# A change to a kernel

A Trainium2 kernel in Tile. Each change is traced through the code before it is run; then its result is given, and at the end why.

## The inputs

From the reference program:

~~~python
D_MODEL = 1024
BATCH = 1
SEQ = 128
DEPTH = 1
DEC_BATCH = 1
DEC_SEQ = 512
PAST_LEN = 128
GRID_W = 64
EPS = 1e-6
CONV_W = 3
N_BRANCH = 4
D_A = 256
H_B = 4
DK_B = 64
DV_B = 64
DQK_B = H_B * DK_B
D_B = H_B * DV_B
HGRN_CHUNK = 32
H_C = 4
HD_C = 64
D_C = H_C * HD_C
NA_ROWS = 8
NA_COLS = 16
NA_QCB = NA_COLS
NA_KCB = 2 * NA_COLS
G_D = 4
D_D = 256
CHUNK_D = 128
D_FF = 2816
IN_SIZES = (D_A, D_A, D_A, DQK_B, DQK_B, DQK_B, D_B, D_B, D_C, D_C, D_C, D_D, D_D)
W_IN = sum(IN_SIZES)
IN_SPLITS = tuple(int(s) for s in np.cumsum(IN_SIZES)[:-1])
kernel_name = 'hybrid_gated_mixers_diffusion_step'
_drawn_inputs = setup_inputs
def setup_inputs(seed: int = 0) -> dict:
    key = jax.random.key(seed)
    ks = jax.random.split(key, 32)
    f32 = jnp.float32
    D = D_MODEL
    def nrm(i, shape, scale):
        return jax.random.normal(ks[i], shape, f32) * scale
    return {
        'x_prompt': nrm(0, (BATCH, SEQ, D), 1.0),
        'x_sample': nrm(1, (DEC_BATCH, DEC_SEQ, D), 1.0),
        'cache_k': nrm(2, (DEC_BATCH, DEPTH, H_C, PAST_LEN, HD_C), 1.0),
        'cache_v': nrm(3, (DEC_BATCH, DEPTH, H_C, PAST_LEN, HD_C), 1.0),
        'state_hgrn': nrm(4, (DEC_BATCH, DEPTH, 2, H_B, DK_B, DV_B), 0.5),
        'c': nrm(5, (DEC_BATCH, D), 1.0),
        'c_ctx': nrm(6, (D,), 1.0),
        'norm1_g': 1.0 + nrm(7, (DEPTH, D), 0.05),
        'norm2_g': 1.0 + nrm(8, (DEPTH, D), 0.05),
        'w_ada': nrm(9, (DEPTH, D, 6 * D), 0.5 * D ** -0.5),
        'b_ada': nrm(10, (DEPTH, 6 * D), 0.01),
        'w_in': nrm(11, (DEPTH, D, W_IN), D ** -0.5),
        'conv_a_w': nrm(12, (DEPTH, CONV_W, D_A), CONV_W ** -0.5),
        'conv_a_b': nrm(13, (DEPTH, D_A), 0.01),
        'hgrn_lb': nrm(14, (DEPTH, 2, DQK_B), 0.5),
        'hgrn_norm_g': 1.0 + nrm(15, (DEPTH, D_B), 0.05),
        'na_rpb': nrm(16, (DEPTH, H_C, 2 * NA_ROWS - 1, 2 * NA_COLS - 1), 0.1),
        'gmlp_norm_g': 1.0 + nrm(17, (DEPTH, D_D), 0.05),
        'gmlp_ws': nrm(18, (DEPTH, G_D, CHUNK_D, CHUNK_D), CHUNK_D ** -0.5),
        'gmlp_b': 1.0 + nrm(19, (DEPTH, G_D, CHUNK_D), 0.05),
        'w_br_a': nrm(20, (DEPTH, D_A, D), D_A ** -0.5),
        'w_br_b': nrm(21, (DEPTH, D_B, D), D_B ** -0.5),
        'w_br_c': nrm(22, (DEPTH, D_C, D), D_C ** -0.5),
        'w_br_d': nrm(23, (DEPTH, D_D, D), D_D ** -0.5),
        'w_gate': nrm(24, (DEPTH, D, N_BRANCH * D), D ** -0.5),
        'b_gate': nrm(25, (DEPTH, N_BRANCH * D), 0.01),
        'w_o': nrm(26, (DEPTH, D, D), D ** -0.5),
        'w_up': nrm(27, (DEPTH, D, 2 * D_FF), D ** -0.5),
        'ffn_conv_w': nrm(28, (DEPTH, CONV_W, 2 * D_FF), CONV_W ** -0.5),
        'ffn_conv_b': nrm(29, (DEPTH, 2 * D_FF), 0.01),
        'w_down': nrm(30, (DEPTH, D_FF, D), D_FF ** -0.5),
        'final_norm_g': 1.0 + nrm(31, (D,), 0.05),
    }
def setup_inputs(seed=0):
    import zlib
    import numpy as np
    out = dict(_drawn_inputs(seed))
    spreads = {}
    factors = {'cache_k': 5.01,
     'cache_v': 4.28,
     'state_hgrn': 8.0,
     'norm2_g': 3.999,
     'b_ada': 3.288,
     'conv_a_b': 47.643,
     'hgrn_norm_g': 8.0,
     'na_rpb': 64.0,
     'gmlp_norm_g': 6.602,
     'gmlp_b': 6.509,
     'b_gate': 8.0,
     'ffn_conv_b': 8.0}
    for name, (base, spread) in spreads.items():
        noise = np.random.default_rng([zlib.crc32(name.encode()), seed]).standard_normal(out[name].shape)
        drawn = base * np.exp(spread * noise) if base else spread * noise
        out[name] = __import__('jax').numpy.asarray(drawn.astype(out[name].dtype))
    for name, factor in factors.items():
        out[name] = (out[name] * factor).astype(out[name].dtype)
    return out
~~~

## The kernel

This version passes the check below. Parts that the changes do not touch are left out, as marked.

~~~python
from contextlib import ExitStack
import numpy as np
import concourse.bass as bass
import concourse.tile as tile
from concourse import mybir
from concourse._compat import with_exitstack
F32 = mybir.dt.float32
F32R = mybir.dt.float32r
U8 = mybir.dt.uint8
AF = mybir.ActivationFunctionType
ALU = mybir.AluOpType
AX = mybir.AxisListType
P = 128
HD = [4, 5, 2.1, 7, 4.4, 1.4, 1.5, 5, 2.0, 2, 11]
NE = [lambda p, v: p, lambda p, v: v]
OUTS = 1
NPAIR = 22
BRIDGE = 4
LORD = "w0 1 5 w1 w2 2 6 3 7"
SPL = 0
WARM = [80, 120]
XP = ()
XE = ()
T = 640
TS = 512
HC = 320
D = 1024
EPS = 1e-6
DFF = 2816
NFF = DFF // P
OFF = dict(ax=0, ab=256, ac=512, q=768, ff=1024, fb=1280, i=1536, g=1792,
           cq=2048, ck=2304, cv=2560, du=2816, dv=3072)
SECTIONS = ["ff", "fb", "q", "i", "g", "dv", "du", "ck", "cq", "cv", "ac", "ax", "ab"]
C_C, C_BADA, C_N1, C_N2 = 0, 16, 64, 72
C_CAW, C_CAB, C_LB, C_HN, C_GN, C_BG = 80, 86, 88, 92, 94, 96
PREV = [(0, 320, 1), (320, 511, 321), (512, 639, 513)]
NEXT = [(1, 320, 0), (320, 512, 319), (513, 640, 512)]
@with_exitstack
def tile_step(ctx: ExitStack, tc: tile.TileContext, a: dict, outs: list, dbg=None):
    nc = tc.nc
    y_prompt, y_sample, o_ck, o_cv, o_st = outs
    PSUM = bass.MemoryType.PSUM
    const = ctx.enter_context(tc.tile_pool(name="const", bufs=1))
    big = ctx.enter_context(tc.tile_pool(name="big", bufs=1))
    wp = ctx.enter_context(tc.tile_pool(name="wp", bufs=3))
    rp = ctx.enter_context(tc.tile_pool(name="rp", bufs=3))
    gp = ctx.enter_context(tc.tile_pool(name="gp", bufs=4))
    dram = ctx.enter_context(tc.tile_pool(name="dram", bufs=1, space=bass.MemoryType.DRAM))
    sp = ctx.enter_context(tc.tile_pool(name="sp", bufs=2))
    psg = ctx.enter_context(tc.tile_pool(name="psg", bufs=2, space=PSUM))
    psm = ctx.enter_context(tc.tile_pool(name="psm", bufs=4, space=PSUM))
# ... lines 52 to 54 left out
    def pe(us):
        now[0] += us
    def step(j):
        try:
            j[0] = now[0] + (next(j[1]) or 0.0) * j[2]
        except StopIteration:
            jobs.remove(j)
    def tick(us):
        now[0] += us
        if busy[0]:
            return
        busy[0] = True
        for j in list(jobs):
            if j[0] <= now[0]:
                step(j)
        busy[0] = False
    def start(gen, delay=0.0, slack=1.0):
        jobs.append([now[0] + delay, gen, slack])
    def drain(done):
        busy[0] = True
        while not done():
            assert jobs
            for j in list(jobs):
                step(j)
            now[0] += 1.0
        busy[0] = False
    cnt = [0]
    def nm(s):
        cnt[0] += 1
        return f"{s}_{cnt[0]}"
    def region(tag, shape, dt=F32):
        return big.tile(shape, dt, tag=tag, name=nm(tag))
    def pm():
        return psm.tile([P, 512], F32, tag="m", name=nm("m"))
    def pg():
        return psg.tile([P, 2, 512], F32, tag="g", name=nm("g"))
    fixed = [False]
    class Ordered:
        def __init__(self, eng):
            self.eng = eng
        def __getattr__(self, name):
            f = getattr(self.eng, name)
            def call(*args, **kw):
                r = f(*args, **kw)
                return tc.keep_in_program_order(r) if fixed[0] else r
            return call
    ten, vec, pool, act, mm = nc.tensor, nc.vector, nc.gpsimd, nc.scalar.activation, nc.tensor.matmul
    ovec, opool, oact = Ordered(nc.vector), Ordered(nc.gpsimd), Ordered(nc.scalar).activation
    def dump(name, ap):
        if dbg is not None and name in dbg:
            nc.sync.dma_start(dbg[name], ap)
    cst = const.tile([P, 160], F32, name="cst")
    ident, id32 = cst[:, 0:P], cst[:, P:160]
    p1 = const.tile([P, P], F32, name="p1t")
    ones = const.tile([P, 32], F32, name="ones")
    onesr = const.tile([P, P], F32R, name="onesr")
    vec.memset(ones, 1.0)
    vec.tensor_copy(onesr.rearrange("p (a b) -> p a b", a=4), ones.unsqueeze(1).to_broadcast([P, 4, 32]))
    heads = const.tile([P, 2], F32, name="heads")
# ... lines 114 to 116 left out
    neghalf = const.tile([P, 20], F32, name="neghalf")
    vec.memset(neghalf, -0.5)
    def load_ada(j, tag):
        r = region(tag, [P, 8, 256])
        nc.sync.dma_start(r, a["w_ada"][j])
        return r
    warm = const.tile([P, 64], mybir.dt.bfloat16, name="warm")
    vec.memset(warm, 0.0)
    wps = pm()
    def warm_up(n):
        for i in range(n):
            mm(wps[0:64, 0:64], warm, warm, start=True, stop=True)
    warm_up(WARM[0])
    xreg0 = region("X0", [P, 2560])
    xreg1 = region("X1", [P, 2560])
    xreg2 = region("F", [P, 2560])
    xt = [xreg0[:, 0:1024], xreg0[:, 1024:2048], xreg1[:, 0:1024], xreg1[:, 1024:2048],
# ... lines 134 to 144 left out
    scv = const.tile([P, 8, 32], F32, name="scv")
    pool.memset(scv, 0.0)
    bada1 = const.tile([P, 48], F32, name="bada1")
    vec.tensor_scalar(bada1, p1[:, C_BADA:C_BADA + 48], 1.0, None, ALU.add)
    dss = const.tile([P, 8], F32, name="dss")
    modt = const.tile([P, 48, 2], F32, name="modt")
    def modulate(f, x):
        if f // 8 in (0, 3):
            vec.tensor_scalar(modt[:, f, :], x, p1[:, C_BADA + f:C_BADA + f + 1], None, ALU.add)
        else:
            ng = (C_N1 if f // 8 == 1 else C_N2) + f % 8
            vec.tensor_scalar(modt[:, f, :], x, bada1[:, f:f + 1], p1[:, ng:ng + 1], ALU.add, ALU.mult)
    def ada_job(j, raw):
        m = pm()
        for k in range(8):
            g = k % 4
            mm(m[32 * g:32 * g + 32, 0:256], scv[:, k, :], raw[:, k, :],
               start=(k < 4), stop=(k >= 4), tile_position=(0, 32 * g))
        pe(1.0)
        ad = gp.tile([P, 256], F32, tag="gt", name=nm("ad"))
# ... lines 165 to 168 left out
        for h in range(2):
            ten.transpose(m2[:, h * P:(h + 1) * P], ad[:, h * P:(h + 1) * P], ident)
        pe(0.25)
        red = sp.tile([P, 2, 2], F32, tag="red", name=nm("red"))
        vec.tensor_reduce(red, m2[:, 0:256].rearrange("p (h g v) -> p h v g", h=2, g=4)[:, :, 0:2, :],
                          AX.X, ALU.add)
        for h in range(2):
            modulate(j * 2 + h, red[:, h, :])
        yield 0
    grows = {}
    gcol = const.tile([P, 2, 2, 8], F32, name="gcol")
    growd = dram.tile([2, 16, P], F32, name="growd")
    def ada_cols(fs, tag="S0"):
        cr = region(tag, [P, 2, D])
        cf = cr.rearrange("p v c -> p (v c)")
        nc.sync.dma_start(cf, a["cc"].rearrange("v c -> (v c)").partition_broadcast(P))
        act(cf, cf, AF.Silu)
        for f in fs:
            raw = region("H", [P, D])
            junk = gp.tile([P, D], mybir.dt.bfloat16, tag="gt", name=nm("junk"))
            nc.sync.dma_start(raw, a["w_adt"][f - 16])
            yield HD[4]
            ar = sp.tile([P, 2], F32, tag="red", name=nm("ar"))
            for v in range(2):
                vec.scalar_tensor_tensor(raw if v else junk, raw, 1.0, cr[:, v], ALU.mult, ALU.mult,
                                         accum_out=ar[:, v:v + 1])
                yield HD[5]
            if f // 8 in (2, 5):
                vec.tensor_scalar(gcol[:, f // 8 // 5, :, f % 8], ar, p1[:, C_BADA + f:C_BADA + f + 1],
                                  None, ALU.add)
                if f % 8 == 7:
                    gain_rows(f // 8 // 5)
            else:
                modulate(f, ar)
        R["ada%d" % f] = True
    def gain_rows(i):
        m = pm()
        ten.transpose(m[0:16, 0:P], gcol[:, i].rearrange("p v f -> p (v f)"), ident)
        pe(0.11)
        g = sp.tile([16, P], F32, tag="gr", name=nm("gr"), bufs=1)
        act(g, m[0:16, 0:P], AF.Copy)
        nc.sync.dma_start(growd[i], g)
    def gain_load(i, tag):
        g = region(tag, [P, 2, D])
        nc.sync.dma_start(g.rearrange("p v c -> p (v c)"),
                          growd[i].rearrange("f c -> (f c)").partition_broadcast(P))
        return g
    def rstd(out, ss, n, inv):
        vec.tensor_scalar(out, ss, inv, EPS, ALU.mult, ALU.add)
        pool.tensor_tensor(out, out, neghalf[:, 0:n], ALU.pow)
    st1 = const.tile([P, 16], F32, name="st1")
    xT = [region("MG0", [P, 4, T]), region("MG1", [P, 4, T])]
    def x_norm(t):
        junk = wp.tile([P, 2, 512], F32, tag="w", name=nm("junk"))
        jf = junk.rearrange("p a b -> p (a b)")
        if t % 2 == 0:
            act(jf, xt[t], AF.Square, accum_out=st1[:, t:t + 1])
        else:
            vec.scalar_tensor_tensor(jf, xt[t], 1.0, xt[t], ALU.mult, ALU.mult,
                                     accum_out=st1[:, t:t + 1])
        rstd(st1[:, 8 + t:9 + t], st1[:, t:t + 1], 1, 1.0 / D)
        (pool if t in XP else vec).tensor_scalar(xt[t], xt[t], st1[:, 8 + t:9 + t], 0.0, ALU.mult, ALU.add)
    def x_turn(t):
        for h in range(2):
            m = pm()
            for k in range(4):
                ten.transpose(m[:, k * 128:(k + 1) * 128],
                              xt[t][:, (h * 4 + k) * 128:(h * 4 + k + 1) * 128], ident)
            dst = xT[h][:, :, t * P:(t + 1) * P]
            src = m.rearrange("p (k c) -> p k c", k=4)
            if h == 0 or t in XE:
                act(dst, src, AF.Copy)
            else:
                vec.tensor_copy(dst, src)
    def nxt(gens):
        for g in gens:
            next(g, None)
    def pair_jobs(p_):
        return [ada_job(j, ada0[j]) for j in (p_, p_ + 4)]
# ... lines 248 to 262 left out
    nxt(js)
    def wsplit(raw, w):
        n = 1
        act(w[0], raw, AF.Copy)
        vec.tensor_tensor(w[1], raw, w[0].bitcast(F32), ALU.subtract)
    def feat(src, kt=8):
        raw = rp.tile([P, kt, P], F32, tag="raw", name=nm("raw"))
        nc.sync.dma_start(raw, src)
        def prep(parts=False, tag=None):
            if tag is None:
                w = wp.tile([P, 2, kt, P], F32R, tag="w", name=nm("w"))
            else:
                w = region(tag, [P, 2, kt, P], F32R)
            act(w[:, 0], raw, AF.Copy)
            low = lambda: vec.tensor_tensor(w[:, 1], raw, w[:, 0].bitcast(F32), ALU.subtract)
            if parts:
                return w, low
            low()
            return w
        return prep
    def rows(src, nk, nc_, tag=None, dma=False):
        raw = rp.tile([P, nk, nc_], F32, tag="raw", name=nm("raw"))
        nc.sync.dma_start(raw, src)
        def prep():
            if tag is None:
                w = wp.tile([P, 2, nk, nc_], F32R, tag="w", name=nm("w"))
            else:
                w = big.tile([P, 2, nk, nc_], F32R, tag=tag, name=nm("w"))
            if dma:
                act(w[:, 0], raw, AF.Copy)
                low_dma(w[:, 1].rearrange("p a b -> p (a b)"), raw.rearrange("p a b -> p (a b)"))
            else:
                wsplit(raw, (w[:, 0], w[:, 1]))
            return w
        return prep
    def gemm(ps, w, k0, kt, rh, rl):
        for c in range(2):
            gemm_half(ps[:, c, 0:HC], c, w, k0, range(kt), kt, rh, rl)
    def gemm_half(o, c, w, k0, ks, kt, rh, rl, ticks=True):
        s = slice(c * HC, (c + 1) * HC)
        for k in ks:
            for i, (h, r) in enumerate(((0, rh), (0, rl), (1, rh))):
                mm(o, w[:, h, k0 + k, :], r(k)[:, s],
                   start=(k == 0 and i == 0), stop=(k == kt - 1 and i == 2))
            if ticks:
                tick(0.41)
            else:
                pe(0.41)
    def xhk(k):
        return xh[:, k, :]
    def xlk(k):
        return xl[k // 4][:, k % 4, :]
    def c2(ap):
        return ap.rearrange("p (c t) -> p c t", c=2)
    R = {}
    def need(tag, key, shape, dt=F32):
        if key not in R:
            R[key] = region(tag, shape, dt)
        return R[key]
    def evac_in(sec, n, ps):
        psv = None if isinstance(ps, list) else ps[:, :, 0:HC]
        if sec in ("ff", "fb"):
            d = 0 if sec == "ff" else 1
            ff = need("A", "FF", [P, 2, 2, T])
            kk = need("B", "KK", [P, 2, 2, T])
            if psv is None:
                for c in range(2):
# ... lines 330 to 339 left out
        elif sec == "q":
            dd = need("D", "HD", [P, 2560])
            act(c2(dd[:, n * T:(n + 1) * T]), psv, AF.Silu)
        elif sec == "g":
            o = need("MG1", "HO", [P, 2560])
            act(c2(o[:, 1280 + n * T:1280 + (n + 1) * T]), psv, AF.Silu)
        elif sec == "du":
            x0 = need("X0", "DX0", [P, 2560])
            act(c2(x0[:, n * T:(n + 1) * T]), psv, AF.Copy)
        elif sec in ("ac", "ax", "ab"):
            if (sec, n) == ("ac", 0):
                drain(lambda: "hgrn_out" in R)
            y = need("MG0", "YA", [P, 2, 2, T])
            if sec == "ac":
                act(c2(y[:, 0, n]), psv, AF.Copy)
                return
            if sec == "ab":
                drain(lambda: "conv" in R)
            x = y[:, 0 if sec == "ax" else 1, n]
            vec.tensor_tensor(c2(x), psv, c2(x), ALU.mult)
            if (sec, n) == ("ab", 1):
                R["ya"] = split_y("A", y[:, 1].rearrange("p n t -> p (n t)"))
        elif sec in ("ck", "cq", "cv"):
            if sec == "cv":
                dst = need("G", "CG", [P, 1280])[:, n * T:(n + 1) * T]
            else:
                f = need("F", "CF", [P, 2560])
                o = 0 if sec == "ck" else 1280
                dst = f[:, o + n * T:o + (n + 1) * T]
            sc = 0.125 if sec == "cq" else 1.0
            cg, cw = (4, 16) if sec == "cq" else (8, 8)
            dv = dst[:, 0:TS].rearrange("p (g r c) -> p r g c", g=cg, r=8)
            for (b, r0, r1) in ((0, 0, 5), (1, 5, 8)):
                src = ps[:, b, 0:(r1 - r0) * 64].rearrange("p (r g c) -> p r g c", g=cg, c=cw)
                act(dv[:, r0:r1], src, AF.Copy, scale=sc)
            act(dst[:, TS:T], ps[:, 1, 192:320], AF.Copy, scale=sc)
    def hgrn():
        ff, kk, hd = R["FF"], R["KK"], R["HD"]
        he = need("E", "HE", [P, 2560])
        qq = region("C", [P, 2, 2, T])
        at = region("MG0", [P, 2, 10, P])
        sq = hd[:, 0:1280]
        ksum = hd[:, 1280:2560]
        vt = he[:, 1280:2560]
        f2 = lambda x: x.rearrange("p n t -> p (n t)")
        pool.tensor_tensor(ksum, f2(kk[:, 0]), f2(kk[:, 1]), ALU.add)
        vec.tensor_tensor(f2(qq[:, 0]), sq, f2(ff[:, 1]), ALU.mult)
        vec.tensor_tensor(f2(qq[:, 1]), sq, f2(ff[:, 0]), ALU.mult)
        yield 1
        def along(x):
            m = pm()
            mv = m[:, 0:20].rearrange("p (r i) -> p i r", r=2)
            for i in range(10):
                mm(mv[:, i, :], x[:, i * P:(i + 1) * P], heads, start=True, stop=True)
                pe(0.22)
                yield 0.5
            return m
        pool.tensor_tensor(ksum, ksum, sq, ALU.mult)
        near = he[:, 0:1280]
        n2, q2 = near.rearrange("p (n j) -> p j n", j=2), lambda d: f2(qq[:, d]).rearrange("p (n j) -> p j n", j=2)
        k2 = lambda d: f2(kk[:, d]).rearrange("p (n j) -> p j n", j=2)
        yield HD[9]
        for j in range(2):
            NE[j](pool, vec).tensor_tensor(n2[:, j], k2(j)[:, j], q2(1 - j)[:, 1 - j], ALU.mult)
        dm = yield from along(ksum)
        near_at = hd[:, 1280:1920].rearrange("p (r i t) -> p r i t", r=2, i=10)
        nat = near_at.rearrange("p r i t -> p (r i) t")
        bc = lambda m: m[:, 0:20].unsqueeze(2).to_broadcast([P, 20, 32])
        vec.tensor_tensor(nat, bc(dm), id32.unsqueeze(1).to_broadcast([P, 20, 32]), ALU.mult)
        def blk(x, B):
            return x.rearrange("p n t -> p (n t)").rearrange("p (n j i) -> p n j i", j=2, i=B)
        def keys(l):
            B = 1 << l
            kl = (he if l % 2 == 0 else hd)[:, 0:1280]
            klv = kl.rearrange("p (n j i) -> p n j i", j=2, i=B)
            pool.tensor_copy(klv[:, :, 0, :], blk(kk[:, 0], B)[:, :, 0, :])
            act(klv[:, :, 1, :], blk(kk[:, 1], B)[:, :, 1, :], AF.Copy)
            return kl
        yield HD[0]
        tot = sp.tile([P, 2, 2, 5], F32, tag="tot", name=nm("tot"), bufs=1)
        for l in range(7):
            B = 1 << l
# ... lines 422 to 428 left out
            W = 64 if l == 6 else 32
# ... lines 430 to 460 left out
            for i, (dst, mul) in enumerate(ups):
                vec.tensor_tensor(dst, dst, mul.to_broadcast([P, nb, B]), ALU.mult)
                if i == 1 and l < 6:
                    kl = keys(l + 1)
            fa = ff.rearrange("p d n t -> p (d n t)").rearrange("p (n j i) -> p n j i", j=2, i=B)
# ... lines 466 to 475 left out
        stt = sp.tile([P, 2, 2, 64], F32, tag="stt", name=nm("stt"), bufs=1)
        def kt_load(d, t, slot):
            m = pm()
            for pr in range(2):
                ten.transpose(m[:, pr * P:(pr + 1) * P], kk[:, d, pr, t * P:(t + 1) * P], ident)
            pe(0.22)
            kt = hd[:, slot * 256:slot * 256 + 256]
            act(kt, m[:, 0:256], AF.Copy)
# ... lines 484 to 518 left out
        ss = sp.tile([P, 20], F32, tag="hss", name=nm("hss"), bufs=1)
# ... lines 520 to 557 left out
    def split_y(tag, y):
        w = region(tag, [P, 2, 2, T], F32R)
        wf = w.rearrange("p h k t -> p h (k t)")
        act(wf[:, 0], y, AF.Copy)
        vec.tensor_tensor(wf[:, 1], y, wf[:, 0].bitcast(F32), ALU.subtract)
        return w
# ... lines 564 to 607 left out
    def attn():
# ... lines 609 to 659 left out
        ast = sp.tile([P, 48], F32, tag="ast", name=nm("ast"), bufs=1)
# ... lines 661 to 698 left out
        def s1(u):
# ... lines 700 to 704 left out
            for hh_ in range(2):
                if n == 0 and pr == 1:
                    nc.sync.dma_start(eb[hh_], a["rpbe"][pr * 2 + hh_])
                pool.tensor_tensor(btt[:, hh_, 0:256], eb[hh_][:, mg * 64:mg * 64 + 256],
# ... lines 709 to 720 left out
            for hh_ in range(2):
# ... lines 722 to 724 left out
                vec.tensor_reduce(st[:, 0:1], s_, AX.X, ALU.max, negate=True)
                act(s_, s_, AF.Exp, bias=st[:, 0:1], accum_out=st[:, 1:2])
        def s2(u):
            pr, n, hh_ = units_[u]
            s_ = sps4[u % 4]
            st = ast[:, 12 + (u % 4) * 3:15 + (u % 4) * 3]
            vec.reciprocal(st[:, 2:3], st[:, 1:2])
            vec.tensor_scalar(s_, s_, st[:, 2:3], None, ALU.mult)
            m = pm()
            for j in range(3):
                ten.transpose(m[:, j * P:(j + 1) * P], s_[:, j * P:(j + 1) * P], ident)
            pe(0.33)
            vec.tensor_copy(ptt[u % 3], m[:, 0:384])
# ... lines 738 to 757 left out
        s1(0)
        yield 2 * HD[2]
        for u in range(0, 16, 2):
            if u < 14:
                s1(u + 2)
                yield HD[6]
            for i in range(2):
                s2(u + i)
                yield 1.2
            s3(u)
            yield HD[8]
        R["yc"] = yc
    ld, rd = {}, {}
    units = []
    def plain(ld, cp):
        units.append((ld, lambda pr: pr(), cp))
    SLACK = {"q": 1.3, "du": 1.4, "ax": 1.0, "cv": 1.1}
    starts = {"q": hgrn, "du": gmlp, "ax": conva, "cv": attn}
    def in_tile(sec, n, w):
        ps = pg()
        gemm(ps, w, 0, 8, xhk, xlk)
        evac_in(sec, n, ps)
        if n == 1:
            R[sec + "_done"] = True
        if n == 1 and sec in starts:
            start(starts[sec](), 1.5, SLACK[sec])
            if sec == "q":
                start(ada_cols(range(16, 40)), HD[7])
    def tok_tile(sec, kh, w):
        if kh == 0:
            g0, g1 = pg(), pg()
            R[sec + "_ps"] = [g0[:, 0, :], g0[:, 1, :], g1[:, 0, :], g1[:, 1, :], pm()]
            if sec == "i":
                dst = need("E", "HE", [P, 2560])[:, 1280:2560]
            else:
                dst = region("X1", [P, 2560])
                R["DX1"] = dst
            R[sec + "_dst"] = dst
        dst = R[sec + "_dst"]
        for t in range(5):
            o = R[sec + "_ps"][t][:, 0:256]
            for k in range(4):
                ts = slice(t * P, (t + 1) * P)
                kx = kh * 4 + k
                for i, (x, h) in enumerate(((xhk, 0), (xlk, 0), (xhk, 1))):
                    mm(o, x(kx)[:, ts], w[:, h, k, :], start=(kx == 0 and i == 0), stop=(kx == 7 and i == 2))
                tick(0.33)
            if kh == 1:
                v = dst[:, t * 256:(t + 1) * 256]
                act(v, o, AF.Copy)
                if sec == "dv":
                    act(dst[:, 1280 + t * 256:1280 + (t + 1) * 256], v, AF.Square,
                        accum_out=dss[:, t:t + 1])
        if kh == 1:
            R[sec + "_done"] = True
    TOK = ["i", "dv"]
    for s in SECTIONS:
        for n in range(2):
            if s in TOK:
                plain(lambda s=s, n=n: rows(a["w_tok"][TOK.index(s), n], 4, 256),
                      lambda w, s=s, n=n: tok_tile(s, n, w))
            else:
                plain(lambda s=s, n=n: feat(a["w_in"][OFF[s] // P + n]),
                      lambda w, s=s, n=n: in_tile(s, n, w))
    hdr = dram.tile([2, P, 4, T], F32, name="hdr")
    BR = ["d", "a", "b", "c"]
    GI = dict(a=0, b=1, c=2, d=3)
    PAIRS = [(bi, n) for bi in range(1, 4) for n in range(4)]
    GPAIR = len(PAIRS)
    ycd = dram.tile([P, 2, 2, T], F32, name="ycd")
    merged = []
    MHT = ["E", "A", "B", "D"]
    mh = []
    def gate_tile(bi, n, w):
# ... lines 832 to 836 left out
        gt = gp.tile([P, T], F32, tag="gt", name=nm("gt"))
        gc = C_BG + GI[br] * 8 + n
        act(c2(gt), ps[:, :, 0:HC], AF.Sigmoid, bias=p1[:, gc:gc + 1])
        if n == 0:
            drain(lambda: "y" + br in R and "hgrn_done" in R)
        if bi == 0 and n % 4 == 0:
            merged.append(region("MG%d" % (n // 4), [P, 4, T]))
        y = R["y" + br]
        pb = pg()
        gemm(pb, w, 8, 2, lambda k: y[:, 0, k, :], lambda k: y[:, 1, k, :])
        mg = merged[n // 4][:, n % 4, :]
        pbv = pb[:, :, 0:HC]
# ... lines 849 to 864 left out
            def ld_(bi=bi, n=n, br=br):
                return feat(a["w_gate"][GI[br] * 8 + n], 10)
            def cp(w, bi=bi, n=n):
                gate_tile(bi, n, w)
            plain(ld_, cp)
    gx, gw = {}, {}
    def g_operands():
        while "yc" not in R:
            yield 1
        nc.sync.dma_start(ycd, R["yc"].bitcast(F32))
# ... lines 875 to 879 left out
        (a11, a12), (a21, a22) = [[x[:, h] for h in range(2)] for x in f]
        ops = {i: region(t, [P, 2, 4, HC], F32R) for i, t in ((6, "X0"), (5, "X1"), (7, "F"))}
        gx["x"] = {i: (x[:, 0], x[:, 1]) for i, x in ops.items()}
        for i, h, c in ((1, 0, 0), (2, 1, 0), (4, 1, 1), (3, 0, 1)):
# ... lines 884 to 898 left out
    def g_split(i, x):
        h, l = gx["x"][i]
        act(h, x, AF.Copy)
        vec.tensor_tensor(l, x, h.bitcast(F32), ALU.subtract)
    def gp_id(p_):
        return PAIRS[p_]
    def gp_load(p_):
        bi, n = gp_id(p_)
        r = [rp.tile([P, 10, P], F32, tag="raw", name=nm("raw"))]
        r.append(region("G", [P, 10, P]) if p_ % 2 else rp.tile([P, 10, P], F32, tag="raw", name=nm("raw")))
        for h in range(2):
            nc.sync.dma_start(r[h], a["w_gp"][GI[BR[bi]] * 4 + n, h])
        return r
    def gunit(p_, i):
        if p_ % 2 == 0:
            return wp.tile([P, 5, 4, P], F32R, tag="w", name=nm("w"))
        return region("CBD"[i], [P, 5, 4, P], F32R)
    def blocks(r):
        return [x[:, 4 * i:4 * i + 4] for x in r for i in range(2)]
    def low(w, x, h):
        ovec.tensor_tensor(w, x, h.bitcast(F32), ALU.subtract)
    def g_a(p_, r):
        w = gw[p_, "A"] = gunit(p_, 0)
        x = r[0][:, 0:8].rearrange("p (i k) c -> p i k c", i=2)
        oact(w[:, 0:2], x, AF.Copy)
        low(w[:, 2:4], x, w[:, 0:2])
        if "H" not in gx:
            gx["H"] = region("H", [P, 2, 4, P], F32R)
        gw[p_, "br"] = [w[:, 4], gx["H"][:, p_ % 2]]
        for b, x in zip(gw[p_, "br"], r):
            oact(b[:, 0:2], x[:, 8:10], AF.Copy)
            low(b[:, 2:4], x[:, 8:10], b[:, 0:2])
    def g_sums(p_, r):
        if "S" not in gx:
            gx["S"] = region("S0", [P, 4, 4, P])
        s = gx["S"]
        b11, b21, b22, b12 = blocks(r)
        ovec.tensor_tensor(s[:, 0], b11, b12, ALU.add)
        ovec.tensor_tensor(s[:, 1], s[:, 0], b22, ALU.add)
        ovec.tensor_tensor(s[:, 2], b12, b22, ALU.add)
        ovec.tensor_tensor(s[:, 3], s[:, 1], b21, ALU.add)
    def g_b(p_):
        s = gx["S"]
        b, c = gw[p_, "B"], gw[p_, "C"] = gunit(p_, 1), gunit(p_, 2)
        oact(b[:, 0:2], s[:, 0:2], AF.Copy)
        oact(b[:, 4], s[:, 2], AF.Copy)
        low(b[:, 2:4], s[:, 0:2], b[:, 0:2])
        low(c[:, 4], s[:, 2], b[:, 4])
    def g_c(p_, r):
        c = gw[p_, "C"]
        for i, x in enumerate((gx["S"][:, 3], r[1][:, 0:4])):
            oact(c[:, i], x, AF.Copy)
            low(c[:, 2 + i], x, c[:, i])
    PROD = {1: ("A", 0, 2), 2: ("A", 1, 3), 5: ("B", 0, 2), 6: ("B", 1, 3), 7: ("B", 4, 4),
            4: ("C", 0, 2), 3: ("C", 1, 3)}
    def gprod(o, p_, i, first):
        u, ih, il = PROD[i]
        wh = gw[p_, u][:, ih]
        wl = gw[p_, "C" if i == 7 else u][:, il]
        xh_, xl_ = gx["x"][i]
        for k in range(4):
            for j, (w, x) in enumerate(((wh, xh_), (wh, xl_), (wl, xh_))):
                mm(o, w[:, k, :], x[:, k, :], start=(first and k == 0 and j == 0),
                   stop=(k == 3 and j == 2), skip_group_check=True)
            tick(0.44)
    def g_branch(p_, i):
        y = R["y" + BR[gp_id(p_)[0]]]
        w = gw[p_, "br"][i]
        pb = pg()
        for c in range(2):
            s = slice(c * HC, (c + 1) * HC)
            for k in range(2):
                for j, (h, x) in enumerate(((0, 0), (0, 1), (2, 0))):
                    mm(pb[:, c, 0:HC], w[:, h + k, :], y[:, x, k, s],
                       start=(k == 0 and j == 0), stop=(k == 1 and j == 2))
                tick(0.44)
        return pb[:, :, 0:HC]
    def g_merge(p_, i, pb):
        bi, n = gp_id(p_)
        n += 4 * i
        gt = gw[p_, "gt", i]
        ovec.tensor_tensor(c2(gt), pb, c2(gt), ALU.mult)
        mg = merged[n // 4][:, n % 4, :]
        ovec.tensor_tensor(mg, mg, gt, ALU.add)
    def g_sig(p_, i, o, x):
        bi, n = gp_id(p_)
        gc = C_BG + GI[BR[bi]] * 8 + n + 4 * i
        oact(o, x, AF.Sigmoid, bias=p1[:, gc:gc + 1])
    def g_pair(p_, r):
        n, q = p_ + 1, p_ - 1
        inner, nx = p_ < GPAIR, n < GPAIR
        if inner:
            b1, b3 = pm()[:, 0:HC], pm()[:, 0:HC]
            ga = gw[p_, "gt", 0] = gp.tile([P, T], F32, tag="gt", name=nm("ga"))
            gb = gw[p_, "gt", 1] = gp.tile([P, T], F32, tag="gt", name=nm("gb"))
# ... lines 994 to 1030 left out
    def g_first():
        r = {0: gp_load(0)}
        g_a(0, r[0])
        g_sums(0, r[0])
        g_b(0)
        g_c(0, r[0])
        return r
# ... lines 1038 to 1054 left out
    if GPAIR:
        GATES = len(units)
# ... lines 1057 to 1059 left out
    st2 = const.tile([P, 16], F32, name="st2")
    wo = {}
    def wo_tile(nh, kk_, w):
# ... lines 1063 to 1077 left out
        for t in range(5):
# ... lines 1079 to 1088 left out
            tmp = gp.tile([P, 512], F32, tag="gt", name=nm("wt"))
# ... lines 1090 to 1096 left out
    x2d = dram.tile([5, P, D], F32, name="x2d")
# ... lines 1098 to 1141 left out
    for nh in range(2):
        for kk_ in range(4):
# ... lines 1144 to 1146 left out
    actd = dram.tile([NPAIR, P, T + 1], F32, name="actd")
    fx = {}
    up = {}
    def up_load(p_):
        r = []
        for h in range(2):
            if h == 1 and p_ % 2 == 1:
                r.append(region("G", [P, 2, 4, P]))
            else:
                r.append(rp.tile([P, 2, 4, P], F32, tag="raw", name=nm("raw")))
            nc.sync.dma_start(r[h], a["w_up"][p_, h])
        return r
    def up_load1(p_):
        r = rp.tile([P, 2, 4, P], F32, tag="raw", name=nm("raw"))
        nc.sync.dma_start(r, a["w_up"][p_, 0])
        return r
    def unit(p_, i):
        tag = None if p_ % 2 else ("MG1" if p_ == 0 else "MG0", "E", "C")[i]
        if tag is None:
            return wp.tile([P, 5, 4, P], F32R, tag="w", name=nm("w"))
        return region(tag, [P, 5, 4, P], F32R)
    def up_a(p_, raw):
        up_ah(p_, raw)
        up_al(p_, raw)
    def up_ah(p_, raw):
        w = up[p_, "A"] = unit(p_, 0)
        oact(w[:, 0:2], raw, AF.Copy)
    def low_dma(w, x):
        oact(w, x, AF.Copy, scale=-1.0)
        opool.dma_start(w, x, accum_op=ALU.add)
    def up_al(p_, raw):
        w = up[p_, "A"]
        if p_ in (2, 3):
            low_dma(w[:, 2:4].rearrange("p a b c -> p (a b c)"), raw.rearrange("p a b c -> p (a b c)"))
            return
        ovec.tensor_tensor(w[:, 2:4], raw, w[:, 0:2].bitcast(F32), ALU.subtract)
    def sums(p_):
        key = "S" if p_ else "S0"
        if key not in fx:
            fx[key] = region("F", [P, 5, 4, P]) if p_ else region("S0", [P, 4, 4, P])
        return fx[key]
    def up_sums(p_, r, part):
        s = sums(p_)
        (b11, b21), (b22, b12) = [[x[:, i] for i in range(2)] for x in r]
        if part == 0:
            ovec.tensor_tensor(s[:, 0], b11, b12, ALU.add)
            ovec.tensor_tensor(s[:, 1], s[:, 0], b22, ALU.add)
            ovec.tensor_tensor(s[:, 2], b12, b22, ALU.add)
        else:
            ovec.tensor_tensor(s[:, 3 + p_ % 2], s[:, 1], b21, ALU.add)
    def up_b(p_):
        s = sums(p_)
        b = up[p_, "B"] = unit(p_, 1)
        c = up[p_, "C"] = unit(p_, 2)
        oact(b[:, 0:2], s[:, 0:2], AF.Copy)
        oact(b[:, 4], s[:, 2], AF.Copy)
        return b, c
    def up_bl(p_):
        s, b, c = sums(p_), up[p_, "B"], up[p_, "C"]
        ovec.tensor_tensor(b[:, 2:4], s[:, 0:2], b[:, 0:2].bitcast(F32), ALU.subtract)
        ovec.tensor_tensor(c[:, 4], s[:, 2], b[:, 4].bitcast(F32), ALU.subtract)
    def up_c(p_, r):
        c = up[p_, "C"]
        for i, x in enumerate((sums(p_)[:, 3 + p_ % 2], r[1][:, 0])):
            oact(c[:, i], x, AF.Copy)
            low_dma(c[:, 2 + i].rearrange("p b c -> p (b c)"), x.rearrange("p b c -> p (b c)"))
    def prod(o, p_, i, first):
        u, ih, il = PROD[i]
        wh = up[p_, u][:, ih]
        wl = up[p_, "C" if i == 7 else u][:, il]
        xh_, xl_ = fx["x"][i]
        for k in range(4):
            for j, (w, x) in enumerate(((wh, xh_), (wh, xl_), (wl, xh_))):
                mm(o, w[:, k, :], x[:, k, :], start=(first and k == 0 and j == 0),
                   stop=(k == 3 and j == 2), skip_group_check=True)
            tick(0.44)
# ... lines 1223 to 1236 left out
    def first_copy(p_):
        s1 = up[p_, "s1"] = gp.tile([P, HC], F32, tag="gt", name=nm("s1"))
        oact(s1, up[p_, "b"][0], AF.Copy)
    def first_sum(p_):
        ovec.tensor_tensor(ubuf(p_, 0)[:, 1:1 + HC], up[p_, "b3"], up[p_, "s1"], ALU.add)
    UW = 642
    def ubuf(p_, i):
        key = ("MG1", "X0")[i] + "u"
        if key not in fx:
            fx[key] = region(key[:-1], [P, 2560])
            for j in range(4):
                z = fx[key][:, UW * j:UW * j + 1]
                opool.memset(z, 0.0)
                if j < 3:
                    opool.memset(fx[key][:, UW * j + TS + 1:UW * j + TS + 2], 0.0)
        o = UW * (p_ % 3)
        return fx[key][:, o:o + UW + 1]
    def tmp(i):
        if i == 2:
            return xz()[:, 3 * 641:3 * 641 + HC]
        ubuf(0, i)
        return fx[("MG1u", "X0u")[i]][:, 3 * UW + 1:3 * UW + 1 + HC]
    def xz():
        if "z" not in fx:
            fx["z"] = region("X1", [P, 2560])
        return fx["z"]
    zc = [0]
    def centre(p_, i):
        n = p_ + 22 * i
        z = up[p_, "z", i] = xz()[:, 641 * (zc[0] % 3):641 * (zc[0] % 3) + 641]
        zc[0] += 1
        oact(z, ubuf(p_, i)[:, 1:642], AF.Identity, scale=p2[:, 44 + n:45 + n], bias=p2[:, 132 + n:133 + n])
    def taps(p_, i):
        n = p_ + 22 * i
        u, z = ubuf(p_, i), up[p_, "z", i]
        ovec.scalar_tensor_tensor(z, u[:, 0:641], p2[:, n:n + 1], z, ALU.mult, ALU.add)
        ovec.scalar_tensor_tensor(z, u[:, 2:643], p2[:, 88 + n:89 + n], z, ALU.mult, ALU.add)
    def gate(p_):
        oact(up[p_, "z", 1], up[p_, "z", 1], AF.Silu)
    def gated(p_):
        za, zg = up[p_, "z", 0], up[p_, "z", 1]
        ovec.tensor_tensor(zg, zg, za, ALU.mult)
    def keep(p_):
        opool.dma_start(actd[p_], up[p_, "z", 1])
    S2 = ((0, 192, 321), (192, HC, 514))
    def up_pair(p_, r):
# ... lines 1283 to 1309 left out
        if inner:
            if p_ + 2 < NPAIR:
                r[p_ + 2] = up_load(p_ + 2)
            elif p_ + 2 == NPAIR:
                fx["a01"] = rp.tile([P, 2, T], F32, tag="raw", name=nm("raw"))
# ... lines 1315 to 1344 left out
    def operands(c0, c1):
        if "t" not in fx:
            fx["t"] = region("X1", [P, 2, 4, HC])
            x6, x5, x7 = fx["xx"] = [region(t, [P, 2, 4, HC], F32R) for t in "ABD"]
            fx["x"].update({i: (x[:, 0], x[:, 1]) for i, x in ((6, x6), (5, x5), (7, x7), (4, hh[1]))})
# ... lines 1350 to 1352 left out
        def split(w, x, dma=False):
            w = w[:, :, :, c0:c1]
            oact(w[:, 0], x, AF.Copy)
            if dma:
                low_dma(w[:, 1], x)
            else:
                ovec.tensor_tensor(w[:, 1], x, w[:, 0].bitcast(F32), ALU.subtract)
# ... lines 1360 to 1366 left out
    def operand3():
        x3 = region("XL1", [P, 2, 4, HC], F32R)
        oact(x3[:, 0], fx["t"][:, 1], AF.Copy)
        ovec.tensor_tensor(x3[:, 1], fx["t"][:, 1], x3[:, 0].bitcast(F32), ALU.subtract)
        fx["x"][3] = x3[:, 0], x3[:, 1]
    def up_all(_):
        fx["x"] = {1: (hh[0][:, 0], hh[0][:, 1]), 2: (hh[0][:, 2], hh[0][:, 3])}
        r1 = {1: up_load1(1)}
        drain(lambda: "n2_2" in R)
        for p_ in range(BRIDGE):
            if p_ + 1 < BRIDGE:
# ... lines 1378 to 1381 left out
            if p_ == 1:
                drain(lambda: "n2_3" in R)
                operands(0, 192)
            if p_ == 2:
                up_b(0)
                up_bl(0)
        drain(lambda: "n2_4" in R)
        r = {0: first}
        operands(192, HC)
        operand3()
        r[1] = up_load(1)
        fixed[0] = True
        for p_ in range(NPAIR + 1):
            up_pair(p_, r)
        fixed[0] = False
        taps(NPAIR - 1, 1)
        gate(NPAIR - 1)
        gated(NPAIR - 1)
        keep(NPAIR - 1)
        start(ada_cols(range(40, 48), "MG1"))
    units.append((lambda: None, lambda pr: up_first(), up_all))
    first = []
    def up_first():
        first.append(up_load1(0))
        first.append(region("H", [P, 2, 4, P]))
        nc.sync.dma_start(first[1], a["w_up"][0, 1])
        up_a(0, first[0])
        up_sums(0, first, 0)
        up_sums(0, first, 1)
    ag = {}
    AGT = ["E", "C", "A", "B", "D"]
    def actk(nh, k):
        if k < 2:
            if nh == 0:
                return fx["a01"][:, k]
            if "fn" not in fx:
                fx["fn"] = region("F", [P, 2560])
                back(fx["fn"][:, 0:2 * T].rearrange("p (n t) -> p n t", n=2), 0, 2)
                nc.sync.dma_start(fx["fn"][:, 1280:2304], a["final_norm_g"].partition_broadcast(P))
            return fx["fn"][:, k * T:(k + 1) * T]
        i = (k - 2) // 4
        if i not in ag:
            ag[i] = region(AGT[i], [P, 4, T])
            back(ag[i], 2 + 4 * i, 6 + 4 * i)
        return ag[i][:, (k - 2) % 4, :]
    def back(dst, n0, n1):
        src = actd[n0:n1].rearrange("n p t -> p n t")
        nc.sync.dma_start(dst[:, :, 0:TS], src[:, :, 0:TS])
        nc.sync.dma_start(dst[:, :, TS:T], src[:, :, TS + 1:T + 1])
    acc = {}
    x2v = {}
    def x2r(tag):
        if tag not in x2v:
            r = x2v[tag] = region(tag, [P, 1280 if tag == "G" else 2560])
            for i in range(1 if tag == "G" else 2):
                nc.sync.dma_start(r[:, i * D:(i + 1) * D], x2d[i + dict(X0=0, X1=2, G=4)[tag]])
        return x2v[tag]
    st3 = const.tile([P, 24], F32, name="st3")
    def down_prep(nh, kk_, pr):
        w = pr()
        if "s" not in fx:
            s_ = region("XH", [P, 4, 2, T], F32R)
            fx["s"] = [s_[:, j] for j in range(4)]
# ... lines 1445 to 1447 left out
        sl = []
        for k in (2 * kk_, 2 * kk_ + 1):
            i = (nh * NFF + k) % 8
            s = fx["s"][i]
            hl = [s[:, 0, :], s[:, 1, :]]
            act(hl[0], actk(nh, k), AF.Copy)
            vec.tensor_tensor(hl[1], actk(nh, k), hl[0].bitcast(F32), ALU.subtract)
            sl.append(hl)
        return w, sl
    def down_tile(nh, kk_, ws):
        if (nh, kk_) == (0, 3):
            x2[0:2] = [x2r("X0")[:, 0:1024], x2r("X0")[:, 1024:2048]]
            x2[4] = x2r("G")[:, 0:1024]
        if (nh, kk_) == (0, 10):
            x2[2:4] = [x2r("X1")[:, 0:1024], x2r("X1")[:, 1024:2048]]
        if kk_ == 0:
            if nh == 0:
                g0, g1, m0 = pg(), pg(), pm()
                acc[0] = [g0[:, 0, :], g0[:, 1, :], g1[:, 0, :], g1[:, 1, :], m0]
            else:
                ms = [pm(), pm(), pm()]
                g0, g1 = pg(), pg()
                acc[1] = ms + [g0[:, 0, :], g1[:, 0, :], pm()]
        batch = [ws]
        if nh == 1 and kk_ >= 8:
            acc.setdefault("hold", []).append(ws)
            if kk_ < 10:
                return
            batch = acc["hold"]
        last = kk_ == 10
        if (nh, kk_) == (0, 10):
            drain(lambda: "ada47" in R)
            grows["g2"] = gain_load(1, "S0")
        for t in range(5):
            halves = ((0, 256), (256, 512)) if nh == 1 and t == 4 else ((0, 512),)
            for c0, c1 in halves:
                for bi, (w, sl) in enumerate(batch):
                    for k in range(2):
                        for i, (hx, hw) in enumerate(((0, 0), (0, 1), (1, 0))):
                            mm(acc[nh][t + c0 // 256][:, 0:c1 - c0], sl[k][hx][:, t * P:(t + 1) * P], w[:, hw, k, c0:c1],
                               start=(kk_ == 0 and k == 0 and i == 0),
                               stop=(last and bi == len(batch) - 1 and k == 1 and i == 2))
                        tick(0.65 * (c1 - c0) / 512)
                if last:
                    down_out(nh, t, c0, c1)
    def down_out(nh, t, c0, c1):
        v = 0 if t < 4 else 1
        cs = slice(nh * 512 + c0, nh * 512 + c1)
        tmp = gp.tile([P, 512], F32, tag="gt", name=nm("dt"))[:, 0:c1 - c0]
        vec.tensor_tensor(tmp, acc[nh][t + c0 // 256][:, 0:c1 - c0], grows["g2"][:, v, cs], ALU.mult)
        xs = x2[t][:, cs]
        fg = fx["fn"][:, 1280:2304]
        vec.tensor_tensor(xs, xs, tmp, ALU.add)
        q = st3[:, t:t + 1]
        if nh == 0:
            act(tmp, xs, AF.Square, accum_out=q)
            pool.tensor_tensor(xs, xs, fg[:, cs], ALU.mult)
            vec.tensor_scalar(q, q, 1.0 / D, EPS, ALU.mult, ALU.add)
            return
        q1 = st3[:, 8 + t:9 + t]
        act(tmp, xs, AF.Square, accum_out=q1)
        vec.scalar_tensor_tensor(q, q1, 1.0 / D, q, ALU.mult, ALU.add)
        if c1 < 512:
# ... lines 1511 to 1521 left out
    for nh in range(2):
        for kk_ in range(11):
            units.append((lambda nh=nh, kk_=kk_: rows(a["w_down"][nh, kk_], 2, 512, None, False),
                          lambda pr, nh=nh, kk_=kk_: down_prep(nh, kk_, pr),
                          lambda w, nh=nh, kk_=kk_: down_tile(nh, kk_, w)))
    DMA_AHEAD, PREP_AHEAD = 4, 2
    UP = len(units) - 23
    def ahead(i):
        for j in range(i, min(i + DMA_AHEAD + 1, len(units))):
            if i <= UP < j or i <= GATES < j:
                break
            if j not in ld:
                ld[j] = units[j][0]()
            if j <= i + PREP_AHEAD and j not in rd:
                rd[j] = units[j][1](ld[j])
    xh = region("XH", [P, 8, T], F32R)
# ... lines 1538 to 1558 left out
    p2 = const.tile([P, 176], F32, name="p2t")
    nc.sync.dma_start(p2, a["p2"])
    lmask = const.tile([P, 5, 32], U8, name="lmask")
    lmr = region("G", [P, 5, 32])
    nc.sync.dma_start(lmr, a["lmask"])
    st_in = const.tile([P, 2, 2, 64], F32, name="st_in")
# ... lines 1565 to 1571 left out
    def sgemm(p_, us):
        ks = (2 * p_, 2 * p_ + 1)
        for i in us:
            for k in ks:
                for h in range(2):
                    for c in range(2):
                        mm(sho[i][c], rd[i][:, h, k, :], xh[:, k, c * HC:(c + 1) * HC],
                           start=(k == 0 and h == 0), stop=False)
            for c in range(2):
                for k in ks:
# ... lines 1582 to 1619 left out
    lbt = const.tile([P, 4, 4], F32, name="lbt")
# ... lines 1621 to 1652 left out
_OUTS = [((1, 128, 1024), "float32"), ((1, 512, 1024), "float32"), ((1, 1, 4, 128, 64), "float32"),
         ((1, 1, 4, 128, 64), "float32"), ((1, 1, 2, 4, 64, 64), "float32")]
def host_arrays(inputs):
# ... lines 1656 to 1659 left out
    def tiles(w, k, c):
        return np.ascontiguousarray(w.reshape(k, P, -1, c).transpose(2, 1, 0, 3))
# ... lines 1662 to 1693 left out
    col = (mgi[None, None, :, None, None] * 8 + ci[None, None, None, None, :]
           - c[None, :, None, None, None] - 1 + 16)
    row, col = np.broadcast_arrays(row, col)
# ... lines 1697 to 1707 left out
    for l in range(5):
        B = 1 << l
# ... lines 1710 to 1713 left out
def build(arrays, dbg_shapes=None):
    import concourse.bacc as _bacc
    nc = _bacc.Bacc("TRN2", target_bir_lowering=False, num_devices=1, dynamic_dma_scratch_size=4096)
    args = {k: nc.dram_tensor(f"in_{k}_dram", v.shape, mybir.dt.from_np(v.dtype), kind="ExternalInput").ap()
            for k, v in arrays.items()}
    outs = [nc.dram_tensor(f"out_{i}_dram", s, mybir.dt.from_np(np.dtype(d)), kind="ExternalOutput").ap()
            for i, (s, d) in enumerate(_OUTS)]
    dbg = None
    if dbg_shapes:
        dbg = {k: nc.dram_tensor(f"dbg_{k}", s, F32, kind="ExternalOutput").ap() for k, s in dbg_shapes.items()}
    with tile.TileContext(nc) as tc:
        tile_step(tc, args, outs, dbg)
    return nc
def kernel(**inputs):
    from concourse.bass_utils import run_bass_kernel_spmd as _run
    arrays = host_arrays(inputs)
    nc = build(arrays)
    r = _run(nc, [{f"in_{k}_dram": v for k, v in arrays.items()}], core_ids=[0])
    return tuple(r.results[0][f"out_{i}_dram"] for i in range(len(_OUTS)))
~~~

## The check

Each version is built for the chip and then run in the instruction-level simulator with its race detector on. The run must end, and the outputs must be finite and agree with the reference within bounds. A version can fail by a data race, a semaphore race, a deadlock, NaN or inf, wrong values, a read of memory that it has not written, or a refusal by the build. The simulator fills memory that was never written with NaN and refuses most reads of bytes that still belong to an earlier tile. Tile gives a tile its slot at its first write; tiles of one tag take their slots in the order in which the code first writes them, while other ready work may be reordered; a deadlock over slots is found when the kernel is built.

## Change 1, to the kernel above

~~~diff
--- before.py
+++ after.py
@@ -11,7 +11,7 @@
 ALU = mybir.AluOpType
 AX = mybir.AxisListType
 P = 128
-HD = [4, 5, 2.1, 7, 4.4, 1.4, 1.5, 5, 2.0, 2, 11]
+HD = [4, 5, 2.1, 7, 2.2, 1.4, 1.5, 5, 2.0, 2, 11]
 NE = [lambda p, v: p, lambda p, v: v]
 OUTS = 1
 NPAIR = 22
@@ -178,20 +178,27 @@
     grows = {}
     gcol = const.tile([P, 2, 2, 8], F32, name="gcol")
     growd = dram.tile([2, 16, P], F32, name="growd")
-    def ada_cols(fs, tag="S0"):
+    def ada_cols(fs, tag, homes):
         cr = region(tag, [P, 2, D])
         cf = cr.rearrange("p v c -> p (v c)")
         nc.sync.dma_start(cf, a["cc"].rearrange("v c -> (v c)").partition_broadcast(P))
         act(cf, cf, AF.Silu)
+        raws = {}
+        def load(f):
+            if f in fs and f not in raws:
+                raws[f] = homes(f)
+                nc.sync.dma_start(raws[f], a["w_adt"][f - 16])
+        load(fs[0])
+        yield HD[4]
         for f in fs:
-            raw = region("H", [P, D])
+            load(f + 1)
+            raw = raws.pop(f)
             junk = gp.tile([P, D], mybir.dt.bfloat16, tag="gt", name=nm("junk"))
-            nc.sync.dma_start(raw, a["w_adt"][f - 16])
-            yield HD[4]
             ar = sp.tile([P, 2], F32, tag="red", name=nm("ar"))
             for v in range(2):
-                vec.scalar_tensor_tensor(raw if v else junk, raw, 1.0, cr[:, v], ALU.mult, ALU.mult,
-                                         accum_out=ar[:, v:v + 1])
+                tc.keep_in_program_order(
+                    vec.scalar_tensor_tensor(raw if v else junk, raw, 1.0, cr[:, v], ALU.mult, ALU.mult,
+                                             accum_out=ar[:, v:v + 1]))
                 yield HD[5]
             if f // 8 in (2, 5):
                 vec.tensor_scalar(gcol[:, f // 8 // 5, :, f % 8], ar, p1[:, C_BADA + f:C_BADA + f + 1],
@@ -200,7 +207,14 @@
                     gain_rows(f // 8 // 5)
             else:
                 modulate(f, ar)
-        R["ada%d" % f] = True
+            yield HD[4]
+        R["ada%d" % fs[-1]] = True
+    def col_home(f):
+        if f % 2 == 0:
+            return region("H", [P, D])
+        if "tots" not in R:
+            return need("X0", "DX0", [P, 2560])[:, 1280:1280 + D]
+        return need("A", "A2", [P, 2560])[:, 0:D]
     def gain_rows(i):
         m = pm()
         ten.transpose(m[0:16, 0:P], gcol[:, i].rearrange("p v f -> p (v f)"), ident)
@@ -358,6 +372,7 @@
             x = y[:, 0 if sec == "ax" else 1, n]
             vec.tensor_tensor(c2(x), psv, c2(x), ALU.mult)
             if (sec, n) == ("ab", 1):
+                drain(lambda: "ada39" in R)
                 R["ya"] = split_y("A", y[:, 1].rearrange("p n t -> p (n t)"))
         elif sec in ("ck", "cq", "cv"):
             if sec == "cv":
@@ -782,7 +797,7 @@
         if n == 1 and sec in starts:
             start(starts[sec](), 1.5, SLACK[sec])
             if sec == "q":
-                start(ada_cols(range(16, 40)), HD[7])
+                start(ada_cols(range(16, 40), "S0", col_home), HD[7])
     def tok_tile(sec, kh, w):
         if kh == 0:
             g0, g1 = pg(), pg()
@@ -1398,7 +1413,7 @@
         gate(NPAIR - 1)
         gated(NPAIR - 1)
         keep(NPAIR - 1)
-        start(ada_cols(range(40, 48), "MG1"))
+        start(ada_cols(range(40, 48), "MG1", lambda f: region("H" if f % 2 else "G", [P, D])))
     units.append((lambda: None, lambda pr: up_first(), up_all))
     first = []
     def up_first():
~~~

### Trace

1. The diff, hunk by hunk.
 - `HD[4]` goes from 4.4 to 2.2, a pacing number for the `ada_cols` yields.
 - `ada_cols(fs, tag, homes)` now prefetches. `load(f)` fills `raws[f]` by DMA, the two `scalar_tensor_tensor` calls are kept in program order, and a trailing `yield HD[4]` is added. The flag becomes `R["ada%d" % fs[-1]]`.
 - New `col_home`: tag H for even f; for odd f, columns 1280:2304 of `DX0` (tag X0) until `"tots"` is in `R`, then `A2` (tag A).
 - `evac_in` at ("ab", 1) gains `drain(lambda: "ada39" in R)` before `split_y("A", ...)`.
 - `in_tile` passes "S0" and `col_home` for 16..39.
 - `up_all` ends with `start(ada_cols(range(40, 48), "MG1", lambda f: region("H" if f % 2 else "G", [P, D])))`. Tags H and G are used in turn.

2. Prefetch indexing, first call. `load(16)`, a yield, then trip f=16 does `load(17)` and pops 16. Middle trip f=27 does `load(28)` and pops 27. Last trip f=39 tries `load(40)`, stopped by `f in fs`. Every popped key was loaded one trip earlier. `fs[-1]` is 39 and 47, the same names that the old `f` gave, so "ada39" and "ada47" still appear.

3. In-place use of `raw`. At v=0 the output is `junk`; at v=1 it is `raw` itself, whose contents nobody reads afterwards. The inputs are SBUF fp32 on VectorE, with an SBUF `accum_out` column. Legal, and unchanged from before.

4. Tag H, first call. Is H refilled while still needed? `load(18)` runs at the top of trip 17, after both passes over raw 16 were issued in trip 16. The new tile follows the old one's last access in code order, so a one-slot tag only makes the DMA wait. The next printed H user is `gx["H"]` in `g_a`, in the gate pairs, after the drain at ("ab", 1). This closes.

5. The X0 home. `need("X0", "DX0", [P, 2560])` now makes `DX0` at trip 16 rather than at "du". "du" writes columns 0:1280 and the home uses 1280:2304, so those two are disjoint. Whether `gmlp` writes the upper half while a prefetched column sits there depends on unseen lines, as does the place that sets `"tots"`. No printed line shows a fault.

6. The A home. `A2` follows `FF` in tag A. The printed later claimant is `split_y("A", ...)`, and the new drain finishes all 24 columns first. Whether `hgrn` reads `FF` after `"tots"` is not visible. The drain steps every job until "ada39" is set, so Python does not stick on printed lines.

7. Program order on the kept instructions. Can keeping a `scalar_tensor_tensor` in order block something it depends on? Its inputs are the DMA of its own raw and `cr`, both issued earlier in code order. Keeping order adds trouble only where code order itself cannot be carried out, so the slot order of the second call has to be checked.

8. Second call, tag G. With "H" if f is odd and "G" if even, G serves 40, 42, 44 and 46. The pool is `big` with `bufs=1`, so tag G has one slot. Before the call, the odd pairs of `up_load` used G, all of them in pairs finished by the end of `up_all`. Who takes G afterwards? `x2r("G")`, called from `down_tile` at `(nh, kk_) == (0, 3)`: `x2[4] = x2r("G")[:, 0:1024]`. It makes a region G and writes it by DMA from `x2d[4]`. That tile is read and rewritten by `down_out` at t=4 through `xs = x2[t][:, cs]`, for nh=0 at kk_=10 and again for nh=1. Are all four G columns loaded before (0, 3)?

9. Timing by hand. `start` has delay 0 and slack 1.0, and is the last line of `up_all`. Each `down_tile` with nh=0 makes 5 × 2 ticks of 0.65, so (0, 3) begins after 30 ticks (19.5 µs). Count in ticks k, with now = 0.65k:
 - k=1: `load(40)` into G, yield 2.2, due at 2.85, so k=5.
 - k=5: trip 40, `load(41)` into H, v=0, yield 1.4, due at 4.65, so k=8. v=1, due at 6.6, so k=11. Finish, yield 2.2, due at 9.35, so k=15.
 - Each trip therefore takes 10 ticks: trip 41 at k=15 does `load(42)` into G, trip 42 at k=25 does `load(43)` into H, trip 43 at k=35 does `load(44)` into G, trip 45 at k=55 does `load(46)` into G.
 
 Tick 35 lies inside the matmul loop of (0, 3), after its opening lines have called `x2r("G")`. Even without rounding to ticks, `load(46)` comes at 2.2 + 5 × 5.0 = 27.2 µs, past 19.5. So at least one G column, and by this count two, is first written after the `x2` tile in the same one-slot tag.

10. What follows from that order. The DMA of raw 44 needs the G slot, which the `x2[4]` tile holds until its last access, in `down_out` for nh=1, t=4.
 - At (0, 10) `drain(lambda: "ada47" in R)` passes in Python, because generating code waits for no hardware.
 - Then `grows["g2"] = gain_load(1, "S0")` reads `growd[1]`, written by `gain_rows(1)` at f=47.
 - `gain_rows` transposes `gcol[:, 1]`, all of f 40..47, column 44 included.
 - Column 44 comes from `ar`, accumulated from raw 44.
 - `down_out` multiplies by `grows["g2"]` before adding into `xs`.
 
 The chain closes: raw 44 waits for G; G is freed only after `down_out` of t=4; `down_out` waits for g2; g2 waits for raw 44.

11. Can another order break the circle? Tiles of one tag are first written in code order, so raw 44 cannot take the slot ahead of the `x2` tile, whose DMA is issued earlier. `x2v` caches the tile, so nothing reloads it. The old form used H alone here, and the printed down phase claims no H, so the old loop never met `x2`.

12. Tag H in the second call: `first[1]` from `up_first` precedes it and belongs to pair 0, so it is done. `cr` on MG1 is as before. Both close.

13. Weighing. The hidden parts around `"tots"`, `gmlp` and `FF` carry some risk that the printed lines do not decide. The G conflict is decided by printed lines on every schedule: a circular slot wait between `x2[4]` and raw 44 (raw 46 likewise). The forecast is a deadlock over slots, found when the kernel is built.

Verdict before the run: it deadlocks (chance of passing: 4 in 100).

### Result

The version deadlocked.

~~~text
DeadlockException: Deadlock detected!
Tile G_811_9491 (needed by I-9492, InstDMACopy from kernel.py::190) is waiting for a slot of tag 'G' of pool 'big' (bufs=1); all of that tag's slots are held by G_810_9473.
Tile H_827_9632 (needed by I-9633, InstDMACopy from kernel.py::190) is waiting for a slot of tag 'H' of pool 'big' (bufs=1); all of that tag's slots are held by H_816_9537.
Tile w_851_9862 (needed by I-9863, InstActivation from kernel.py::280) is waiting for a slot of tag 'w' of pool 'wp' (bufs=3); all of that tag's slots are held by w_835_9700, w_839_9745, w_842_9788.
Tile g_856_9874 (needed by I-9895, InstMatmult from kernel.py::1502) is waiting for a slot of tag 'g' of pool 'psg' (bufs=2); all of that tag's slots are held by g_787_9319, g_788_9320.
Tile raw_860_9920 (needed by I-9921, InstDMACopy from kernel.py::299) is waiting for a slot of tag 'raw' of pool 'rp' (bufs=3); all of that tag's slots are held by raw_841_9756, raw_843_9795, raw_852_9869.
If the tiles on a line above must be live at the same time, raise bufs= for their tag or give some of them another tag.
  line 1745, in kernel: nc = build(arrays)
  line 1739, in build: with tile.TileContext(nc) as tc:
~~~

## Why change 1 failed

Another version passed the same check. Against the failing version:

~~~diff
--- before.py
+++ after.py
@@ -1413,7 +1413,11 @@
         gate(NPAIR - 1)
         gated(NPAIR - 1)
         keep(NPAIR - 1)
-        start(ada_cols(range(40, 48), "MG1", lambda f: region("H" if f % 2 else "G", [P, D])))
+        def down_home():
+            if "col" not in fx:
+                fx["col"] = region("X1", [P, 2560])
+            return fx["col"][:, 0:D]
+        start(ada_cols(range(40, 48), "MG1", lambda f: region("H", [P, D]) if f % 2 else down_home()))
     units.append((lambda: None, lambda pr: up_first(), up_all))
     first = []
     def up_first():
@@ -1474,6 +1478,8 @@
             x2[0:2] = [x2r("X0")[:, 0:1024], x2r("X0")[:, 1024:2048]]
             x2[4] = x2r("G")[:, 0:1024]
         if (nh, kk_) == (0, 10):
+            drain(lambda: "ada47" in R)
+            grows["g2"] = gain_load(1, "S0")
             x2[2:4] = [x2r("X1")[:, 0:1024], x2r("X1")[:, 1024:2048]]
         if kk_ == 0:
             if nh == 0:
@@ -1490,9 +1496,6 @@
                 return
             batch = acc["hold"]
         last = kk_ == 10
-        if (nh, kk_) == (0, 10):
-            drain(lambda: "ada47" in R)
-            grows["g2"] = gain_load(1, "S0")
         for t in range(5):
             halves = ((0, 256), (256, 512)) if nh == 1 and t == 4 else ((0, 512),)
             for c0, c1 in halves:
~~~

The second `ada_cols` call sends even columns to tag G: `lambda f: region("H" if f % 2 else "G", [P, D])`. `big` has `bufs=1`, so G has one slot. At `(nh, kk_) == (0, 3)` `x2[4] = x2r("G")[:, 0:1024]` first writes its tile there, while later even columns are still to be loaded. The message shows this: `G_811_9491`, needed by a DMA, waits on `G_810_9473`. The waiting DMA is at line 190, which by the diff's line numbers is the `nc.sync.dma_start(raws[f], ...)` of `load`, so `G_811` is a column. `G_810` has the name number just before it; between two columns in G the code also numbers an H tile, `junk` and `ar`, so the holder is the `x2` tile.

Tiles of one tag are first written in code order. A column loaded after `x2[4]` cannot have the slot until `down_out` at t=4 of nh=1 has finished with that tile. That multiplies by `grows["g2"]`, which comes from `growd[1]`, written by `gain_rows(1)` from `gcol`, which holds all of columns 40 to 47. The circle closes; the H, w, g and raw lines are work queued behind it.

The repair moves even columns to one X1 tile, `fx["col"]`, and moves `drain(lambda: "ada47" in R)` ahead of `x2r("X1")`, so every column access precedes the next X1 tile. That is a cure. The rule is from the code and the stated slot order, and the message confirms it.

On a chip. The build stops while the instructions are being ordered, so no program exists and nothing reaches a chip.

The trace in hindsight. Steps 8 to 10 decided it: one G slot, columns first written after `x2[4]`, and g2 needing every column. Recounting step 9: ten ticks a trip, `load(44)` at k=35 and `load(46)` at k=55, with (0, 3) starting after 30 ticks. The count stands if `tick` alone advances the time there, since `down_prep` is partly left out. The message gives no column number for the waiting tile; by the count it is column 44. Steps 5 and 6 rested on left-out lines about `"tots"`, `gmlp` and `FF`; the passing version keeps `col_home` and the ("ab", 1) drain, so the simulator found no fault there. The second-call H tag of step 12 is kept too and passes.

To carry over. When a paced background job is given a one-slot tag, list every later tile of that tag and count whether the job's last load comes before it. If not, check whether that tile's release needs the job's result.
